# A change to a kernel

A Trainium2 kernel in Tile. Each change is traced through the code before it is run; then its result is given, and at the end why.

## The inputs

From the reference program:

~~~python
D_MODEL = 1024
BATCH = 1
SEQ = 2048
DEPTH = 1
DEC_BATCH = 1
DEC_SEQ = 64
PAST_LEN = 512
CHUNK = 64
LEFT_CHUNKS = 8
WINDOW_ROWS = LEFT_CHUNKS * CHUNK
BAND = (LEFT_CHUNKS + 1) * CHUNK
D_MIX = D_MODEL
W_A = D_MIX // 2
H_A = 8
DH_A = W_A // H_A
W_B = D_MIX - W_A
H_B = 4
DK_B = W_B // H_B
DV_B = W_B // H_B
REL_CLIP = 128
GLA_BLOCK = 16
EPS = 1e-6
ATTN_SCALE = DH_A ** -0.5
NEG_INF = -1e30
N_IN = 4 * W_A + 4 * W_B
SPLITS = [W_A, 2 * W_A, 3 * W_A, 4 * W_A, 4 * W_A + W_B, 4 * W_A + 2 * W_B, 4 * W_A + 3 * W_B]
kernel_name = 'hymba_chunkattn_hgrn2_stream_step'
_drawn_inputs = setup_inputs
def setup_inputs(seed: int = 0) -> dict:
    key = jax.random.key(seed)
    ks = jax.random.split(key, 12)
    f32 = jnp.float32
    R = min(WINDOW_ROWS, PAST_LEN)
    return {
        'x_prompt': jax.random.normal(ks[0], (BATCH, SEQ, D_MODEL), f32),
        'x_sample': jax.random.normal(ks[1], (DEC_BATCH, DEC_SEQ, D_MODEL), f32),
        'cache_attn_k': jax.random.normal(ks[2], (DEPTH, DEC_BATCH, R, H_A, DH_A), f32),
        'cache_attn_v': jax.random.normal(ks[3], (DEPTH, DEC_BATCH, R, H_A, DH_A), f32),
        'state_hgrn': 0.5 * jax.random.normal(ks[4], (DEPTH, DEC_BATCH, H_B, DK_B, DV_B), f32),
        'ln_in_g': 1.0 + 0.02 * jax.random.normal(ks[5], (DEPTH, D_MODEL), f32),
        'w_in': jax.random.normal(ks[6], (DEPTH, D_MODEL, N_IN), f32) * D_MODEL ** -0.5,
        'rel_bias': 0.1 * jax.random.normal(ks[7], (DEPTH, H_A, 2 * REL_CLIP + 1), f32),
        'lb_gamma': 0.1 * jax.random.normal(ks[8], (DEPTH + 1, W_B), f32),
        'hg_norm_g': 1.0 + 0.02 * jax.random.normal(ks[9], (DEPTH, H_B, DV_B), f32),
        'w_out': jax.random.normal(ks[10], (DEPTH, D_MIX, D_MODEL), f32) * D_MIX ** -0.5,
        'ln_f_g': 1.0 + 0.02 * jax.random.normal(ks[11], (D_MODEL,), f32),
    }
def setup_inputs(seed=0):
    import zlib
    import numpy as np
    out = dict(_drawn_inputs(seed))
    spreads = {}
    factors = {'cache_attn_k': 2.909, 'rel_bias': 8.0, 'hg_norm_g': 7.435, 'ln_f_g': 2.821}
    for name, (base, spread) in spreads.items():
        noise = np.random.default_rng([zlib.crc32(name.encode()), seed]).standard_normal(out[name].shape)
        drawn = base * np.exp(spread * noise) if base else spread * noise
        out[name] = __import__('jax').numpy.asarray(drawn.astype(out[name].dtype))
    for name, factor in factors.items():
        out[name] = (out[name] * factor).astype(out[name].dtype)
    return out
~~~

## The kernel

This version passes the check below. Parts that the changes do not touch are left out, as marked.

~~~python
from contextlib import ExitStack
import concourse.bass as bass
import concourse.tile as tile
from concourse import mybir
from concourse.masks import make_identity
from concourse._compat import with_exitstack
F32 = mybir.dt.float32
F32R = mybir.dt.float32r
U32 = mybir.dt.uint32
AF = mybir.ActivationFunctionType
ALU = mybir.AluOpType
PSUM = bass.MemoryType.PSUM
DRAM = bass.MemoryType.DRAM
P = 128
D = 1024
KT = D // P
SEQ = 2048
DEC = 64
WIN = 512
NPAIR = 4
NHB = 4
EPS = 1e-6
WBUFS = 2
RAWB = 2
XNB = 3
ACCB = 2
TRB = 2
BIG = 1e30
SUPER = [
    (0, 768, [(0, 384), (384, 384)]),
    (768, 768, [(0, 384), (384, 384)]),
    (1536, 576, [(0, 256), (256, 320)]),
]
@with_exitstack
def hymba_step(
# ... lines 36 to 41 left out
    state_in,
    ln_in_g,
    w_in,
    rel_rev,
# ... lines 46 to 57 left out
):
# ... lines 59 to 63 left out
    sp = nc.sync
    act.preload_act_table_set("natural_log_exp_and_others")
    cst = ctx.enter_context(tc.tile_pool(name="cst", bufs=1))
    wk = ctx.enter_context(tc.tile_pool(name="wk", bufs=2))
    dr = ctx.enter_context(tc.tile_pool(name="dr", bufs=1, space=DRAM))
    ps = ctx.enter_context(tc.tile_pool(name="ps", bufs=2, space=PSUM))
    uid = [0]
    def T(pool_, shape, dt, tag, **kw):
        uid[0] += 1
        return pool_.tile(list(shape), dt, tag=tag, name=f"{tag}_{uid[0]}", **kw)
    def psum(tag, shape=(P, 512), bufs=None):
        return T(ps, shape, F32, tag, bufs=bufs)
    def acc_ps():
        return psum("acc", bufs=ACCB)
    def s_ps():
        return psum("s", (P, 2, 512), bufs=1)
    def tr_ps():
        return psum("tr", bufs=TRB)
    def pv_ps():
        return psum("pv", bufs=1)
    def f32(ap):
        return ap.bitcast(F32)
    ident = T(cst, [P, P], F32, "ident")
    make_identity(nc, ident)
    flip = T(cst, [P, P], F32, "flip")
    ones = T(cst, [P, P], F32, "ones")
    mask = T(cst, [P, P], U32, "mask")
    eps_t = T(cst, [P, 1], F32, "eps")
    pool.memset(eps_t, EPS)
    one_t = T(cst, [P, 1], F32, "one")
    pool.memset(one_t, 1.0)
    reset = T(cst, [P, 384], F32, "reset")
    asb = [T(cst, [P, P], F32, f"asb{i}") for i in range(3)]
    g_norm = T(cst, [P, NHB], F32, "gnorm")
    lb = T(cst, [P, NHB], F32, "lb")
    oml = T(cst, [P, NHB], F32, "oml")
    st_p = [T(cst, [P, P], F32, f"stp{h}") for h in range(NHB)]
    st_s = T(cst, [P, NHB, P], F32, "sts")
    def late_constants():
        pool.memset(ones, 1.0)
        maskf = T(cst, [P, P], F32, "maskf")
        pool.memset(maskf, 1.0)
        pool.affine_select(out=maskf, in_=maskf, pattern=[[1, P]], compare_op=ALU.is_ge, fill=0.0,
                           base=0, channel_multiplier=-1)
        dve.tensor_copy(mask, maskf)
        pool.memset(flip, 1.0)
        pool.affine_select(out=flip, in_=flip, pattern=[[1, P]], compare_op=ALU.is_equal, fill=0.0,
                           base=-(P - 1), channel_multiplier=1)
        pool.memset(reset, 1.0)
        pool.memset(reset.rearrange("p (b t) -> p b t", t=32)[:, :, 0:1], 0.0)
        for a in asb:
            pool.memset(a, 0.0)
        sp.dma_start(g_norm, hg_norm_g)
        lbg = T(cst, [P, 2, NHB], F32, "lbg")
        sp.dma_start(lbg, lb_gamma)
        lmx = T(cst, [P, NHB], F32, "lmx")
        le = T(cst, [P, 2, NHB], F32, "le")
        dve.tensor_tensor(lmx, lbg[:, 0], lbg[:, 1], ALU.max)
        for i in range(2):
            dve.tensor_sub(le[:, i], lbg[:, i], lmx)
        act.activation(le, le, AF.Exp)
        dve.tensor_add(lmx, le[:, 0], le[:, 1])
        dve.reciprocal(lmx, lmx)
        dve.tensor_mul(lb, le[:, 0], lmx)
        dve.tensor_scalar(oml, lb, -1.0, 1.0, ALU.mult, ALU.add)
        sp.dma_start(st_s, state_in.rearrange("h k v -> k h v"))
    mixd = [T(dr, [8, P, n], F32, f"mixd{i}") for i, (_, n, _) in enumerate(SUPER)]
    carry = [[T(dr, [P, 5, 512], F32, f"carry{s}_{p}") for p in range(NPAIR)] for s in range(2)]
    biasd = [T(dr, [P, 2, 640], F32, f"biasd{p}") for p in range(NPAIR)]
    def load_bias(sb, p):
# ... lines 134 to 138 left out
        sp.dma_start(win, bass.AP(rel_rev.tensor, 2 * p * 383, [[1, P], [383, 2], [1, 256]]))
        far = T(wk, [P, 2], F32, "far", bufs=1)
        sp.dma_start(far, bass.AP(rel_rev.tensor, 2 * p * 383, [[0, P], [383, 2]]))
        pw = acc_ps()
        pe.matmul(pw, flip, win.rearrange("p h c -> p (h c)"), start=True, stop=True)
        for h in range(2):
            dve.tensor_scalar(nb[:, h, 0:384], reset, 0.0, far[:, h : h + 1], ALU.mult, ALU.subtract)
        dve.tensor_scalar(nb[:, :, 384:640], pw.rearrange("p (h c) -> p h c", h=2), -1.0, None, ALU.mult)
        dve.memset(nb[64:128, :, 0:64], BIG)
        dve.memset(nb[0:64, :, 576:640], BIG)
        sp.dma_start(biasd[p], nb)
        return nb
    pa = ctx.enter_context(tc.tile_pool(name="pa", bufs=1))
    px = ctx.enter_context(tc.tile_pool(name="px", bufs=1))
    stkG = ExitStack()
    pg = stkG.enter_context(tc.tile_pool(name="pg", bufs=1, side="right"))
    g_in = T(px, [P, D], F32, "gin")
    sp.dma_start(g_in, ln_in_g.rearrange("(o d) -> o d", o=1).broadcast_to([P, D]))
    def rstd_of(ss, rows, n):
        r = T(wk, [P, 1], F32, "rstd", bufs=4)
        act.activation(r[:rows], ss[:rows], AF.Ln, bias=eps_t[:rows], scale=1.0 / n)
        act.activation(r[:rows], r[:rows], AF.Exp, scale=-0.5)
        return r
    def x_rows(tok, rows):
        if tok < SEQ:
            return x_prompt[tok : tok + rows, :]
        return x_sample[tok - SEQ : tok - SEQ + rows, :]
    def x_steps(sb, i, xt):
        t0, n, blocks = SUPER[sb]
        off, bn = blocks[i]
        xs = []
        def step(c):
            if not xs:
                xs.append(T(px, [P, KT, 384], F32R, "xh", bufs=2))
                xs.append(T(px, [P, KT, 384], F32R, "xl", bufs=2))
                xt.append((xs[0], xs[1], off, bn))
            xh, xl = xs
            rows = min(P, bn - c)
            xn = T(px, [P, D], F32, "xn", bufs=XNB)
            sp.dma_start(xn[:rows], x_rows(t0 + off + c, rows))
            junk = T(px, [P, D], mybir.dt.bfloat16, "junk", bufs=1)
            ss = T(wk, [P, 1], F32, "ss", bufs=4)
            act.activation(junk[:rows], xn[:rows], AF.Square, accum_out=ss[:rows])
            r = rstd_of(ss, rows, D)
            dve.scalar_tensor_tensor(xn[:rows], xn[:rows], r[:rows], g_in[:rows], ALU.mult, ALU.mult)
            for half in range(2):
                pt = acc_ps()
                for j in range(4):
                    kt = half * 4 + j
                    pe.transpose(pt[:, j * P : j * P + rows], xn[:rows, kt * P : (kt + 1) * P],
                                 ident[:rows, :rows])
                src = pt.rearrange("p (j t) -> p j t", t=P)[:, :, :rows]
                dh = xh[:, half * 4 : half * 4 + 4, c : c + rows]
                dl = xl[:, half * 4 : half * 4 + 4, c : c + rows]
                act.copy(dh, src)
                dve.tensor_sub(dl, src, f32(dh))
        return [lambda c=c: step(c) for c in range(0, bn, P)]
    def load_w(nt):
        wh = T(px, [P, KT, P], F32R, "wh", bufs=WBUFS)
        wl = T(px, [P, KT, P], F32R, "wl", bufs=WBUFS)
        raw = T(px, [P, KT, P], F32, "wraw", bufs=RAWB)
        sp.dma_start(raw, w_in[nt].rearrange("p (k n) -> p k n", k=KT))
        act.copy(wh, raw)
        pool.tensor_sub(wl, raw, f32(wh))
        return wh, wl
    def project(nt, xt, evac):
        wh, wl = load_w(nt)
        for xh, xl, off, bn in xt:
            acc = acc_ps()
            for kt in range(KT):
                for i, (w, x) in enumerate(((wh, xh), (wh, xl), (wl, xh))):
                    pe.matmul(acc[:, :bn], w[:, kt, :], x[:, kt, :bn],
                              start=(kt == 0 and i == 0), stop=(kt == KT - 1 and i == 2))
            evac(acc[:, :bn], off, bn)
            if between:
                between.pop(0)()
    between = []
    def parts(xt, split):
        if split is None:
            yield xt
            return
        for i, steps in enumerate(split):
            between.extend(steps)
            yield [xt[i]]
            while between:
                between.pop(0)()
    def sigmoid(dst, src, bn):
        act.activation(dst, src, AF.Exp, scale=-1.0)
        act.activation(dst, dst, AF.Ln, bias=one_t)
        act.activation(dst, dst, AF.Exp, scale=-1.0)
    def split_k(src, kd, kl, c0, n):
        act.copy(kd[0:64, 0, c0 : c0 + n], src[0:64])
        act.copy(kd[64:128, 1, c0 : c0 + n], src[64:128])
        dve.tensor_sub(kl[0:64, c0 : c0 + n], src[0:64], f32(kd[0:64, 0, c0 : c0 + n]))
        dve.tensor_sub(kl[64:128, c0 : c0 + n], src[64:128], f32(kd[64:128, 1, c0 : c0 + n]))
        dve.tensor_copy(kd[64:128, 0, c0 : c0 + n], kd[0:64, 0, c0 : c0 + n])
        dve.tensor_copy(kd[0:64, 1, c0 : c0 + n], kd[64:128, 1, c0 : c0 + n])
    def split_v(src, v, t0, nt, rows):
        s4 = src.rearrange("p t (h d) -> p t h d", h=2)
        dh = v[:rows, t0 : t0 + nt, 0::3, :]
        act.copy(dh, s4)
        dve.tensor_sub(v[:rows, t0 : t0 + nt, 1:3, :], s4, f32(dh))
    def proj_a(sb, p, xt, split=None):
        t0, n, _ = SUPER[sb]
        q = T(pa, [P, 2, 768], F32R, "q", bufs=2)
        kd = T(pa, [P, 2, 1280], F32R, "kd")
        kl = T(pa, [P, 1280], F32R, "kl")
        v = T(pa, [P, 10, 4, 64], F32R, "v")
        sg = T(pa, [P, 768], F32, "sga", bufs=2)
        last = sb == len(SUPER) - 1
        if sb:
# ... lines 250 to 252 left out
            sp.dma_start(f32(v[:, 0:4].rearrange("p t s d -> p (t s d)")),
                         cd[:, 3:5, :].rearrange("p a c -> p (a c)"))
        def ev_q(acc, off, bn):
            c = slice(off, off + bn)
            act.activation(q[0:64, 0, c], acc[0:64], AF.Copy, scale=-0.125)
            act.activation(q[64:128, 1, c], acc[64:128], AF.Copy, scale=-0.125)
            dve.scalar_tensor_tensor(q[64:128, 0, c], acc[0:64], -0.125, f32(q[0:64, 0, c]),
                                     ALU.mult, ALU.subtract)
            dve.scalar_tensor_tensor(q[0:64, 1, c], acc[64:128], -0.125, f32(q[64:128, 1, c]),
                                     ALU.mult, ALU.subtract)
        def ev_k(acc, off, bn):
            split_k(acc, kd, kl, 512 + off, bn)
            if last:
                kn = T(wk, [P, 384], F32, "vT", bufs=2)
                act.copy(kn[:, :bn], acc)
                to_rows(kn, off, bn, nk_prompt, nk_sample, None)
        def to_rows(src, off, bn, out_p, out_s, v_):
            pt = acc_ps()
            nt = (bn + P - 1) // P
# ... lines 272 to 275 left out
            for a, b, rows in ((0, full, P), (full, nt, bn - full * P)):
# ... lines 277 to 281 left out
                if out_p is not None:
# ... lines 283 to 289 left out
                    else:
                        sp.dma_start(out_s[:, p * P : (p + 1) * P], st[:rows, 0])
        def ev_v(acc, off, bn):
            vt = T(wk, [P, 384], F32, "vT", bufs=2)
            act.copy(vt[:, :bn], acc)
            to_rows(vt, off, bn, nv_prompt if last else None, nv_sample if last else None, v)
        def ev_g(acc, off, bn):
            sig = T(wk, [P, 384], F32, "sig", bufs=2)
            sigmoid(sig[:, :bn], acc, bn)
            dve.tensor_mul(sg[:, off : off + bn], sig[:, :bn], acc)
        bias = load_bias(sb, p)
# ... lines 301 to 312 left out
    def softmax_rows(h, q, kd, kl, bias, qc, rows, spans, bcol, nk):
        sps = s_ps()
        hs = slice(0, 64) if h == 0 else slice(64, 128)
        for i, (k0, kn) in enumerate(spans):
            pe.matmul(sps[:rows, i, :kn], q[:, h, qc : qc + rows], kd[:, h, k0 : k0 + kn], start=True, stop=False)
        for i, (k0, kn) in enumerate(spans):
            pe.matmul(sps[:rows, i, :kn], q[hs, h, qc : qc + rows], kl[hs, k0 : k0 + kn], start=False, stop=True)
        s = T(wk, [P, 640], F32, "s", bufs=2)
        nm = T(wk, [P, 2], F32, "nm", bufs=4)
        if len(spans) == 1 or spans[0][1] == spans[1][1]:
            ns, kn = len(spans), spans[0][1]
            dve.tensor_tensor_reduce(
                s[:rows, :nk].rearrange("p (a c) -> p a c", a=ns), sps[:rows, :ns, :kn],
                bias[:rows, h, bcol : bcol + nk].rearrange("p (a c) -> p a c", a=ns),
                1.0, 3e38, ALU.add, ALU.min, nm[:rows, 0:1])
        else:
            c0 = 0
            for i, (k0, kn) in enumerate(spans):
                dve.tensor_tensor_reduce(s[:rows, c0 : c0 + kn], sps[:rows, i, :kn],
                                         bias[:rows, h, bcol + c0 : bcol + c0 + kn],
                                         1.0, 3e38, ALU.add, ALU.min, nm[:rows, i : i + 1])
                c0 += kn
            dve.tensor_tensor(nm[:rows, 0:1], nm[:rows, 0:1], nm[:rows, 1:2], ALU.min)
        sm = T(wk, [P, 1], F32, "sm", bufs=4)
        pr = T(wk, [P, 640], F32, "pr", bufs=2)
        act.activation(pr[:rows, :nk], s[:rows, :nk], AF.Exp, bias=nm[:rows, 0:1], scale=-1.0,
                       accum_out=sm[:rows])
        dve.reciprocal(sm[:rows], sm[:rows])
        pool.tensor_tensor(pr[:rows, :nk], pr[:rows, :nk], sm[:rows].to_broadcast([rows, nk]), ALU.mult)
        return pr
    def finish_pv(h, pv, ol, qn):
        if h == 0:
            act.copy(ol[0:64, :qn], pv[64:128, :qn])
            dve.tensor_add(ol[0:64, :qn], ol[0:64, :qn], pv[0:64, :qn])
        else:
            act.copy(ol[64:128, :qn], pv[0:64, :qn])
            dve.tensor_add(ol[64:128, :qn], ol[64:128, :qn], pv[64:128, :qn])
    def vcols(v, t, h, rows):
        return v[:rows, t, 2 * h : 2 * h + 2, :].rearrange("p s d -> p (s d)")
    def pv_group(h, v, items, qn):
        pv = pv_ps()
        groups, cur, used = [], [], 0
        for it in items:
            w = sum(x[2] for x in it[2])
            if used + w > 512:
                groups.append(cur)
                cur, used = [], 0
            cur.append((it, used))
            used += w
        groups.append(cur)
        first = True
        nmm = 2 * len(items)
        k = 0
        for g in groups:
            pt = tr_ps()
            wid = 0
            krows = max(it[1] for it, _ in g)
            for it, off in g:
                t, kr, qs = it
                o = off
                for pr, c, rows, qo in qs:
                    pe.transpose(pt[:kr, o : o + rows], pr[:rows, c : c + kr], ident[:rows, :rows])
                    o += rows
                wid = o
            ph = T(wk, [P, 512], F32R, "ph", bufs=2)
            pl = T(wk, [P, 512], F32R, "pl", bufs=2)
            if all(it[1] == krows for it, _ in g):
                pieces = [(krows, 0, wid)]
            else:
                pieces = [(it[1], off, off + sum(x[2] for x in it[2])) for it, off in g]
            for kr, a, b in pieces:
                act.copy(ph[:kr, a:b], pt[:kr, a:b])
                dve.tensor_sub(pl[:kr, a:b], pt[:kr, a:b], f32(ph[:kr, a:b]))
            for it, off in g:
                t, kr, qs = it
                w = sum(x[2] for x in qs)
                q0 = qs[0][3]
                for src in (ph, pl):
                    pe.matmul(pv[:, q0 : q0 + w], vcols(v, t, h, kr), src[:kr, off : off + w],
                              start=(k == 0), stop=(k == nmm - 1))
                    k += 1
        return pv
    def proc_a(sb, p, data):
        q, kd, kl, v, sg, bias = data
        t0, n, _ = SUPER[sb]
        npr = min(n, SEQ - t0)
        for g0 in range(0, npr, 256):
            mix = T(wk, [P, 256], F32, "mixa", bufs=2)
            for h in range(2):
                prs = []
                for b in range(2):
                    blk = (t0 + g0) // P + b
                    nk = min(5, blk + 1) * P
                    qc = g0 + b * P
                    kend = 512 + qc + P
                    k0 = kend - nk
                    if nk == 640:
                        spans = [(k0, 320), (k0 + 320, 320)]
                    else:
                        spans = [(k0, nk)]
                    prs.append((softmax_rows(h, q, kd, kl, bias, qc, P, spans, 640 - nk, nk), nk))
                b0 = (t0 + g0) // P
                kt_lo = max(0, b0 - 4)
                items = []
                def piece(kt, b):
                    pr, nk = prs[b]
                    first = b0 + b + 1 - nk // P
                    return (pr, (kt - first) * P, P, b * P)
                base = t0 // P - 4
                full = [kt for kt in range(max(0, b0 - 3), b0 + 1)]
                for kt in full:
                    items.append((kt - base, P, [piece(kt, 0), piece(kt, 1)]))
                if b0 - 4 >= 0:
                    items.append((b0 - 4 - base, P, [piece(b0 - 4, 0)]))
                items.append((b0 + 1 - base, P, [piece(b0 + 1, 1)]))
                pv = pv_group(h, v, items, 256)
                finish_pv(h, pv, mix, 256)
            pool.tensor_mul(mix, mix, sg[:, g0 : g0 + 256])
            sp.dma_start(mixd[sb][p, :, g0 : g0 + 256], mix)
        if npr < n:
            sample_a(sb, p, data, npr)
    def sample_a(sb, p, data, c0):
        q, kd, kl, v, sg, bias = data
        ck = T(wk, [P, 4, P], F32, "ck", bufs=1)
        sp.dma_start(ck, cache_k[:, p * P : (p + 1) * P].rearrange("(t q) d -> q t d", q=P))
        pt = tr_ps()
        for j in range(4):
            pe.transpose(pt[:, j * P : (j + 1) * P], ck[:, j, :], ident)
        split_k(pt, kd, kl, 0, 512)
        cv = T(wk, [P, 4, P], F32, "ck", bufs=1)
        sp.dma_start(cv, cache_v[:, p * P : (p + 1) * P].rearrange("(t q) d -> q t d", q=P))
        split_v(cv, v, 0, 4, P)
        mix = T(wk, [P, 256], F32, "mixa", bufs=2)
        for h in range(2):
            pr = softmax_rows(h, q, kd, kl, bias, c0, DEC, [(0, 512), (512 + c0, DEC)], 0, 576)
            items = [(t, P, [(pr, t * P, DEC, 0)]) for t in range(4)]
            items.append((4 + c0 // P, DEC, [(pr, 512, DEC, 0)]))
            pv = pv_group(h, v, items, DEC)
            finish_pv(h, pv, mix, DEC)
        pool.tensor_mul(mix[:, :DEC], mix[:, :DEC], sg[:, c0 : c0 + DEC])
        sp.dma_start(mixd[sb][p, :, c0 : c0 + DEC], mix[:, :DEC])
    def proj_g(sb, h, xt, split=None):
        qs = T(pg, [P, 768], F32, "gq", bufs=1)
        kk = T(pg, [P, 768], F32, "gk", bufs=1)
        bc = T(pg, [P, 768], F32, "gb", bufs=1)
        iv = T(pg, [P, 6, P], F32, "gi", bufs=1)
        sg = T(pg, [P, 768], F32, "gg", bufs=1)
        def ev_f(acc, off, bn):
            c = slice(off, off + bn)
            f = T(wk, [P, 384], F32, "sig", bufs=2)
            sigmoid(f[:, :bn], acc, bn)
            dve.tensor_scalar(f[:, :bn], f[:, :bn], oml[:, h : h + 1], lb[:, h : h + 1], ALU.mult, ALU.add)
            dve.tensor_scalar(kk[:, c], f[:, :bn], -1.0, 1.0, ALU.mult, ALU.add)
            act.activation(f[:, :bn], f[:, :bn], AF.Ln)
            dve.tensor_tensor_scan(bc[:, c], reset[:, :bn], f[:, :bn], 0.0, ALU.mult, ALU.add)
        def ev_q(acc, off, bn):
            sig = T(wk, [P, 384], F32, "sig", bufs=2)
            sigmoid(sig[:, :bn], acc, bn)
            dve.tensor_mul(qs[:, off : off + bn], sig[:, :bn], acc)
        def ev_i(acc, off, bn):
            it = T(wk, [P, 384], F32, "vT", bufs=2)
            act.copy(it[:, :bn], acc)
            pt = acc_ps()
            full = bn // P
            for j in range((bn + P - 1) // P):
                r = min(P, bn - j * P)
                pe.transpose(pt[:r, j * P : (j + 1) * P], it[:, j * P : j * P + r], ident)
            t = off // P
            act.copy(iv[:, t : t + full, :], pt[:, : full * P].rearrange("p (t d) -> p t d", d=P))
            if bn % P:
                r = bn % P
                act.copy(iv[:r, t + full, :], pt[:r, full * P : (full + 1) * P])
        def ev_g(acc, off, bn):
            sig = T(wk, [P, 384], F32, "sig", bufs=2)
            sigmoid(sig[:, :bn], acc, bn)
            dve.tensor_mul(sg[:, off : off + bn], sig[:, :bn], acc)
        for part in parts(xt, split):
            project(20 + h, part, ev_f)
            project(16 + h, part, ev_q)
            project(24 + h, part, ev_i)
            project(28 + h, part, ev_g)
        return qs, kk, bc, iv, sg
    batch_no = [0]
    def proc_g(sb, h, data):
        qs, kk, bc, iv, sg = data
        t0, n, blocks = SUPER[sb]
        for off, bn in blocks:
            nb = bn // 32
            c = slice(off, off + bn)
            b3 = bc[:, c].rearrange("p (b t) -> p b t", t=32)
            def tmp(tag):
                return T(pg, [P, 384], F32, tag, bufs=1)
            def v3(t):
                return t[:, :bn].rearrange("p (b t) -> p b t", t=32)
# ... lines 507 to 523 left out
            E = v3(eb)[:, :, 31]
# ... lines 525 to 563 left out
            for i, (cc, nbk, smp) in enumerate(chunks):
# ... lines 565 to 567 left out
                S = st_s[:, h] if smp else st_p[h]
                A = asb[batch_no[0] % 3]
# ... lines 570 to 579 left out
                pe.transpose(pg_[:w, 128:256], kh[:, cc : cc + w], ident)
                kn = T(pg, [P, P], F32, "kn", bufs=2)
                dve.copy_predicated(A[:w, :w], mask[:w, :w], pg_[:w, :w])
                act.copy(kn[:w], pg_[:w, 128:256])
                pe.matmul(pg_[:, 256:384], kn[:w], iv[:w, ti, :], start=True, stop=True)
                if not zero:
                    pe.matmul(pg_[:, 384 : 384 + w], S, qh[:, cc : cc + w], start=True, stop=False)
                pe.matmul(pg_[:, 384 : 384 + w], iv[:w, ti, :], A[:w, :w], start=zero, stop=True)
                if zero:
                    dve.tensor_copy(S, pg_[:, 256:384])
                else:
                    dve.scalar_tensor_tensor(S, S, et[:, i : i + 1], pg_[:, 256:384], ALU.mult, ALU.add)
                act.copy(ob[:, cc : cc + w], pg_[:, 384 : 384 + w])
                if smp:
                    sp.dma_start(ns_sample[h], S)
                elif t0 + off + cc + P == SEQ:
                    sp.dma_start(ns_prompt[h], S)
            o2 = tmp("q0")
            act.activation(o2[:, :bn], ob[:, :bn], AF.Square)
            pn = psum("g", bufs=1)
            pe.matmul(pn[:, :bn], ones, o2[:, :bn], start=True, stop=True)
            rs = tmp("k0")
            act.activation(rs[:, :bn], pn[:, :bn], AF.Ln, bias=eps_t, scale=1.0 / P)
            act.activation(rs[:, :bn], rs[:, :bn], AF.Exp, scale=-0.5)
            og = T(pg, [P, 384], F32, "og", bufs=1)
            dve.scalar_tensor_tensor(og[:, :bn], ob[:, :bn], g_norm[:, h : h + 1], rs[:, :bn], ALU.mult, ALU.mult)
            pool.tensor_mul(og[:, :bn], og[:, :bn], sg[:, c])
            sp.dma_start(mixd[sb][4 + h, :, c], og[:, :bn])
    def load_wo(kt, hi, lo):
        raw = T(px, [P, D], F32, "xn", bufs=XNB)
        sp.dma_start(raw, w_out[kt * P : (kt + 1) * P, :])
        act.copy(hi, raw)
        (dve if kt % 2 else pool).tensor_sub(lo, raw, f32(hi))
        return hi, lo
    def load_wo_three(kts):
        hi = T(px, [P, KT, 384], F32R, "xh", bufs=2).rearrange("p k n -> p (k n)")
        lo = T(px, [P, KT, 384], F32R, "xl", bufs=2).rearrange("p k n -> p (k n)")
        return [load_wo(kt, hi[:, i * D : (i + 1) * D], lo[:, i * D : (i + 1) * D]) for i, kt in enumerate(kts)]
    def out_phase(wo, sb):
        t0, n, _ = SUPER[sb]
        for c in range(0, n, P):
            rows = min(P, n - c)
            tok = t0 + c
            mr = T(px, [P, KT, P], F32, "wraw", bufs=RAWB)
            sp.dma_start(mr[:, :, :rows], mixd[sb][:, :, c : c + rows].rearrange("f p t -> p f t"))
            xr = T(px, [P, D], F32, "xn", bufs=XNB)
            sp.dma_start(xr[:rows], x_rows(tok, rows))
            mh = T(px, [P, KT, P], F32R, "wh", bufs=WBUFS)
            ml = T(px, [P, KT, P], F32R, "wl", bufs=WBUFS)
            act.copy(mh[:, :, :rows], mr[:, :, :rows])
            dve.tensor_sub(ml[:, :, :rows], mr[:, :, :rows], f32(mh[:, :, :rows]))
            for half in range(2):
                hs = slice(half * 512, half * 512 + 512)
                acc = acc_ps()
                for kt in range(KT):
                    wh, wl = wo[kt]
                    for i, (m, w) in enumerate(((mh, wh), (ml, wh), (mh, wl))):
                        pe.matmul(acc[:rows], m[:, kt, :rows], w[:, hs],
                                  start=(kt == 0 and i == 0), stop=(kt == KT - 1 and i == 2))
                dve.tensor_add(xr[:rows, hs], xr[:rows, hs], acc[:rows])
            junk = T(px, [P, D], mybir.dt.bfloat16, "junk", bufs=1)
            ss = T(wk, [P, 1], F32, "ss", bufs=4)
            act.activation(junk[:rows], xr[:rows], AF.Square, accum_out=ss[:rows])
            r = rstd_of(ss, rows, D)
            dve.scalar_tensor_tensor(xr[:rows], xr[:rows], r[:rows], g_in[:rows], ALU.mult, ALU.mult)
            if tok < SEQ:
                sp.dma_start(y_prompt[tok : tok + rows, :], xr[:rows])
            else:
                sp.dma_start(y_sample, xr[:rows])
    nsb = len(SUPER)
    xt, nxt = [], []
    for step in x_steps(0, 0, xt):
        step()
    late_constants()
    for sb in range(nsb):
        last = sb == nsb - 1
        for g in range(4):
            if g == 0:
                dg = proj_g(sb, g, xt, [x_steps(sb, 1, xt), []])
            else:
                dg = proj_g(sb, g, xt)
            proc_g(sb, g, dg)
            if last and g == 3:
                stkG.close()
                sp.dma_start(g_in, ln_f_g.rearrange("(o d) -> o d", o=1).broadcast_to([P, D]))
                pw = ctx.enter_context(tc.tile_pool(name="pw", bufs=1, side="right"))
                wo = [load_wo(kt, T(pw, [P, D], F32R, f"woh{kt}"), T(pw, [P, D], F32R, f"wol{kt}"))
                      for kt in range(3)]
                da = proj_a(sb, g, xt, [[], []])
                wo += load_wo_three(range(3, 6))
                wo += load_wo_three(range(6, 8))
            elif g == 3:
                da = proj_a(sb, g, xt, [[], x_steps(sb + 1, 0, nxt)])
                xt, nxt = nxt, []
            else:
                da = proj_a(sb, g, xt)
            proc_a(sb, g, da)
    for sb in range(nsb):
        out_phase(wo, sb)
_INS = ['x_prompt', 'x_sample', 'cache_attn_k', 'cache_attn_v', 'state_hgrn', 'ln_in_g', 'w_in',
        'rel_bias', 'lb_gamma', 'hg_norm_g', 'w_out', 'ln_f_g']
_OUTS = [((2048, 1024), 'float32'), ((64, 1024), 'float32'), ((512, 512), 'float32'), ((512, 512), 'float32'),
         ((4, 128, 128), 'float32'), ((64, 512), 'float32'), ((64, 512), 'float32'), ((4, 128, 128), 'float32')]
_SHAPES = [(1, 2048, 1024), (1, 64, 1024), (1, 1, 512, 8, 64), (1, 1, 512, 8, 64), (1, 1, 4, 128, 128),
# ... lines 684 to 707 left out
def kernel(**inputs):
# ... lines 709 to 715 left out
    for name in _INS:
        a = _np.ascontiguousarray(_layout(name, _np.asarray(inputs[name])))
        arrays[f"in_{name}_dram"] = a
        args.append(nc.dram_tensor(f"in_{name}_dram", a.shape, _mybir.dt.from_np(a.dtype), kind="ExternalInput").ap())
    for i, (shape, dtype) in enumerate(_OUTS):
        dt = _mybir.dt.from_np(_np.dtype(dtype))
        args.append(nc.dram_tensor(f"out_{i}_dram", shape, dt, kind="ExternalOutput").ap())
# ... lines 723 to 727 left out
~~~

## The check

Each version is built for the chip and then run in the instruction-level simulator with its race detector on. The run must end, and the outputs must be finite and agree with the reference within bounds. A version can fail by a data race, a semaphore race, a deadlock, NaN or inf, wrong values, a read of memory that it has not written, or a refusal by the build. The simulator fills memory that was never written with NaN and refuses most reads of bytes that still belong to an earlier tile. Tile gives a tile its slot at its first write; tiles of one tag take their slots in the order in which the code first writes them, while other ready work may be reordered; a deadlock over slots is found when the kernel is built. The race detector takes semaphore waits and drains, with what follows from them, as order. Queue order serves between TensorE's matmuls and transposes, except in the row-tile case below; on another engine it does not order a compute instruction's write after an earlier compute instruction's read, whatever the distance. It also counts as data races, when nothing orders them, two engines on one PSUM bank and 32-partition quadrant, reads included; two matmuls from different row tiles of one tiling mode into one bank and quadrant; and two Pool instructions in which different Q7 cores both read or both write the same 16 partitions, the cores being counted from each operand's start partition. A wait on an engine's compute instruction covers its earlier compute instructions. Most reads of SBUF or PSUM bytes last written under another tensor's name are refused, padding included.

## Change 1, to the kernel above

~~~diff
--- before.py
+++ after.py
@@ -26,6 +26,10 @@
 ACCB = 2
 TRB = 2
 BIG = 1e30
+XTAG = [["tr", "tr"], ["s", "acc"], ["s", "acc"]]
+WARM = [14, 4, 4]
+FIRST_TAGS = ["tr", "s", "tr"]
+FIRST_POOL = [0, 0, 0]
 SUPER = [
     (0, 768, [(0, 384), (384, 384)]),
     (768, 768, [(0, 384), (384, 384)]),
@@ -86,13 +90,14 @@
     ident = T(cst, [P, P], F32, "ident")
     make_identity(nc, ident)
     flip = T(cst, [P, P], F32, "flip")
-    ones = T(cst, [P, P], F32, "ones")
+    ones = T(cst, [P, P], F32R, "ones")
     mask = T(cst, [P, P], U32, "mask")
     eps_t = T(cst, [P, 1], F32, "eps")
     pool.memset(eps_t, EPS)
     one_t = T(cst, [P, 1], F32, "one")
     pool.memset(one_t, 1.0)
     reset = T(cst, [P, 384], F32, "reset")
+    zeros = T(cst, [P, DEC], F32, "zeros")
     asb = [T(cst, [P, P], F32, f"asb{i}") for i in range(3)]
     g_norm = T(cst, [P, NHB], F32, "gnorm")
     lb = T(cst, [P, NHB], F32, "lb")
@@ -100,15 +105,16 @@
     st_p = [T(cst, [P, P], F32, f"stp{h}") for h in range(NHB)]
     st_s = T(cst, [P, NHB, P], F32, "sts")
     def late_constants():
-        pool.memset(ones, 1.0)
-        maskf = T(cst, [P, P], F32, "maskf")
+        maskf = asb[0]
         pool.memset(maskf, 1.0)
+        dve.tensor_copy(ones, maskf)
         pool.affine_select(out=maskf, in_=maskf, pattern=[[1, P]], compare_op=ALU.is_ge, fill=0.0,
                            base=0, channel_multiplier=-1)
         dve.tensor_copy(mask, maskf)
         pool.memset(flip, 1.0)
         pool.affine_select(out=flip, in_=flip, pattern=[[1, P]], compare_op=ALU.is_equal, fill=0.0,
                            base=-(P - 1), channel_multiplier=1)
+        pool.memset(zeros, 0.0)
         pool.memset(reset, 1.0)
         pool.memset(reset.rearrange("p (b t) -> p b t", t=32)[:, :, 0:1], 0.0)
         for a in asb:
@@ -153,7 +159,8 @@
     stkG = ExitStack()
     pg = stkG.enter_context(tc.tile_pool(name="pg", bufs=1, side="right"))
     g_in = T(px, [P, D], F32, "gin")
-    sp.dma_start(g_in, ln_in_g.rearrange("(o d) -> o d", o=1).broadcast_to([P, D]))
+    def load_gain(g):
+        sp.dma_start(g_in, g.rearrange("(o d) -> o d", o=1).broadcast_to([P, D]))
     def rstd_of(ss, rows, n):
         r = T(wk, [P, 1], F32, "rstd", bufs=4)
         act.activation(r[:rows], ss[:rows], AF.Ln, bias=eps_t[:rows], scale=1.0 / n)
@@ -176,20 +183,31 @@
             rows = min(P, bn - c)
             xn = T(px, [P, D], F32, "xn", bufs=XNB)
             sp.dma_start(xn[:rows], x_rows(t0 + off + c, rows))
+            if t0 + off + c == 0:
+                load_gain(ln_in_g)
             junk = T(px, [P, D], mybir.dt.bfloat16, "junk", bufs=1)
             ss = T(wk, [P, 1], F32, "ss", bufs=4)
             act.activation(junk[:rows], xn[:rows], AF.Square, accum_out=ss[:rows])
             r = rstd_of(ss, rows, D)
-            dve.scalar_tensor_tensor(xn[:rows], xn[:rows], r[:rows], g_in[:rows], ALU.mult, ALU.mult)
-            for half in range(2):
-                pt = acc_ps()
-                for j in range(4):
-                    kt = half * 4 + j
-                    pe.transpose(pt[:, j * P : j * P + rows], xn[:rows, kt * P : (kt + 1) * P],
+            eng = pool if t0 + off == 0 and FIRST_POOL[c // P] else dve
+            eng.scalar_tensor_tensor(xn[:rows], xn[:rows], r[:rows], g_in[:rows], ALU.mult, ALU.mult)
+            tag = XTAG[sb][i]
+            first = t0 + off == 0
+            if first:
+                tag = FIRST_TAGS[c // P]
+            if tag == "s":
+                ptiles = [(0, 8, s_ps().rearrange("p h c -> p (h c)"))]
+            else:
+                ptiles = [(k0, k0 + 4, None) for k0 in (0, 4)]
+            for k0, k1, pt in ptiles:
+                if pt is None:
+                    pt = acc_ps() if tag == "acc" else psum(tag, bufs={"g": 1, "tr": TRB, "pv": 1}[tag])
+                for kt in range(k0, k1):
+                    pe.transpose(pt[:, (kt - k0) * P : (kt - k0) * P + rows], xn[:rows, kt * P : (kt + 1) * P],
                                  ident[:rows, :rows])
                 src = pt.rearrange("p (j t) -> p j t", t=P)[:, :, :rows]
-                dh = xh[:, half * 4 : half * 4 + 4, c : c + rows]
-                dl = xl[:, half * 4 : half * 4 + 4, c : c + rows]
+                dh = xh[:, k0:k1, c : c + rows]
+                dl = xl[:, k0:k1, c : c + rows]
                 act.copy(dh, src)
                 dve.tensor_sub(dl, src, f32(dh))
         return [lambda c=c: step(c) for c in range(0, bn, P)]
@@ -333,6 +351,8 @@
                                          1.0, 3e38, ALU.add, ALU.min, nm[:rows, i : i + 1])
                 c0 += kn
             dve.tensor_tensor(nm[:rows, 0:1], nm[:rows, 0:1], nm[:rows, 1:2], ALU.min)
+        return softmax_exp(s, nm, rows, nk)
+    def softmax_exp(s, nm, rows, nk):
         sm = T(wk, [P, 1], F32, "sm", bufs=4)
         pr = T(wk, [P, 640], F32, "pr", bufs=2)
         act.activation(pr[:rows, :nk], s[:rows, :nk], AF.Exp, bias=nm[:rows, 0:1], scale=-1.0,
@@ -341,16 +361,20 @@
         pool.tensor_tensor(pr[:rows, :nk], pr[:rows, :nk], sm[:rows].to_broadcast([rows, nk]), ALU.mult)
         return pr
     def finish_pv(h, pv, ol, qn):
-        if h == 0:
-            act.copy(ol[0:64, :qn], pv[64:128, :qn])
-            dve.tensor_add(ol[0:64, :qn], ol[0:64, :qn], pv[0:64, :qn])
-        else:
-            act.copy(ol[64:128, :qn], pv[0:64, :qn])
-            dve.tensor_add(ol[64:128, :qn], ol[64:128, :qn], pv[64:128, :qn])
+        hs, ls = (slice(0, 64), slice(64, 128)) if h == 0 else (slice(64, 128), slice(0, 64))
+        act.copy(ol[hs, :qn], pv[ls, 0, :qn])
+        for i in range(2):
+            dve.tensor_add(ol[hs, :qn], ol[hs, :qn], pv[hs, i, :qn])
+    def split_p(pt, pieces):
+        ph = T(wk, [P, 2, 512], F32R, "ph", bufs=2)
+        for kr, a, b in pieces:
+            act.copy(ph[:kr, 0, a:b], pt[:kr, a:b])
+            dve.tensor_sub(ph[:kr, 1, a:b], pt[:kr, a:b], f32(ph[:kr, 0, a:b]))
+        return ph
     def vcols(v, t, h, rows):
         return v[:rows, t, 2 * h : 2 * h + 2, :].rearrange("p s d -> p (s d)")
     def pv_group(h, v, items, qn):
-        pv = pv_ps()
+        pv = pv_ps().rearrange("p (s q) -> p s q", s=2)
         groups, cur, used = [], [], 0
         for it in items:
             w = sum(x[2] for x in it[2])
@@ -360,13 +384,11 @@
             cur.append((it, used))
             used += w
         groups.append(cur)
-        first = True
-        nmm = 2 * len(items)
         k = 0
         for g in groups:
             pt = tr_ps()
             wid = 0
-            krows = max(it[1] for it, _ in g)
+            krows = g[0][0][1]
             for it, off in g:
                 t, kr, qs = it
                 o = off
@@ -374,23 +396,14 @@
                     pe.transpose(pt[:kr, o : o + rows], pr[:rows, c : c + kr], ident[:rows, :rows])
                     o += rows
                 wid = o
-            ph = T(wk, [P, 512], F32R, "ph", bufs=2)
-            pl = T(wk, [P, 512], F32R, "pl", bufs=2)
-            if all(it[1] == krows for it, _ in g):
-                pieces = [(krows, 0, wid)]
-            else:
-                pieces = [(it[1], off, off + sum(x[2] for x in it[2])) for it, off in g]
-            for kr, a, b in pieces:
-                act.copy(ph[:kr, a:b], pt[:kr, a:b])
-                dve.tensor_sub(pl[:kr, a:b], pt[:kr, a:b], f32(ph[:kr, a:b]))
+            ph = split_p(pt, [(krows, 0, wid)])
             for it, off in g:
                 t, kr, qs = it
                 w = sum(x[2] for x in qs)
                 q0 = qs[0][3]
-                for src in (ph, pl):
-                    pe.matmul(pv[:, q0 : q0 + w], vcols(v, t, h, kr), src[:kr, off : off + w],
-                              start=(k == 0), stop=(k == nmm - 1))
-                    k += 1
+                pe.matmul(pv[:, :, q0 : q0 + w], vcols(v, t, h, kr), ph[:kr, :, off : off + w],
+                          start=(k == 0), stop=(k == len(items) - 1))
+                k += 1
         return pv
     def proc_a(sb, p, data):
         q, kd, kl, v, sg, bias = data
@@ -442,13 +455,44 @@
         cv = T(wk, [P, 4, P], F32, "ck", bufs=1)
         sp.dma_start(cv, cache_v[:, p * P : (p + 1) * P].rearrange("(t q) d -> q t d", q=P))
         split_v(cv, v, 0, 4, P)
+        spans = [(0, 512), (512 + c0, DEC)]
+        sps = s_ps()
+        s = T(wk, [P, 640], F32, "s", bufs=2)
+        nm = T(wk, [P, 2], F32, "nm", bufs=4)
+        z = c0 + DEC
+        dve.tensor_copy(q[:, :, z : z + DEC], zeros.unsqueeze(1).to_broadcast([P, 2, DEC]))
+        dve.tensor_copy(q[:, 1, z + DEC : z + 2 * DEC], f32(q[:, 1, c0 : c0 + DEC]))
+        for i, (k0, kn) in enumerate(spans):
+            for h in range(2):
+                pe.matmul(sps[:, i, :kn], q[:, h, (c0, z)[h] : (c0, z)[h] + P],
+                          kd[:, h, k0 : k0 + kn], start=(h == 0), stop=False)
+        for i, (k0, kn) in enumerate(spans):
+            for h in range(2):
+                hs = slice(64 * h, 64 * h + 64)
+                pe.matmul(sps[:, i, :kn], q[hs, h, (c0, z)[h] : (c0, z)[h] + P], kl[hs, k0 : k0 + kn], start=False, stop=(h == 1))
+        for h in range(2):
+            hs = slice(64 * h, 64 * h + 64)
+            for i, kn in enumerate((512, DEC)):
+                dve.tensor_tensor_reduce(s[hs, i * 512 : i * 512 + kn], sps[hs, i, :kn],
+                                         bias[hs, h, 64 * h + i * 512 : 64 * h + i * 512 + kn],
+                                         1.0, 3e38, ALU.add, ALU.min, nm[hs, i : i + 1])
+        dve.tensor_tensor(nm[:, 0:1], nm[:, 0:1], nm[:, 1:2], ALU.min)
+        pr = softmax_exp(s, nm, P, 576)
+        pt = tr_ps()
+        for j in range(4):
+            pe.transpose(pt[:, j * P : (j + 1) * P], pr[:, j * P : (j + 1) * P], ident)
+        p5 = tr_ps()
+        pe.transpose(p5[:DEC, :P], pr[:, 512:576], ident)
+        ps_ = [split_p(pt, [(P, 0, 512)]), split_p(p5, [(DEC, 0, P)])]
         mix = T(wk, [P, 256], F32, "mixa", bufs=2)
+        pv = pv_ps().rearrange("p (h s q) -> p h s q", h=2, s=2)[:, :, :, :DEC]
         for h in range(2):
-            pr = softmax_rows(h, q, kd, kl, bias, c0, DEC, [(0, 512), (512 + c0, DEC)], 0, 576)
-            items = [(t, P, [(pr, t * P, DEC, 0)]) for t in range(4)]
-            items.append((4 + c0 // P, DEC, [(pr, 512, DEC, 0)]))
-            pv = pv_group(h, v, items, DEC)
-            finish_pv(h, pv, mix, DEC)
+            for j in range(5):
+                kr = P if j < 4 else DEC
+                cc = (j % 4) * P + h * DEC
+                pe.matmul(pv[:, h], vcols(v, j if j < 4 else 4 + c0 // P, h, kr), ps_[j // 4][:kr, :, cc : cc + DEC],
+                          start=(j == 0), stop=(j == 4))
+            finish_pv(h, pv[:, h], mix, DEC)
         pool.tensor_mul(mix[:, :DEC], mix[:, :DEC], sg[:, c0 : c0 + DEC])
         sp.dma_start(mixd[sb][p, :, c0 : c0 + DEC], mix[:, :DEC])
     def proj_g(sb, h, xt, split=None):
@@ -594,10 +638,14 @@
                     sp.dma_start(ns_sample[h], S)
                 elif t0 + off + cc + P == SEQ:
                     sp.dma_start(ns_prompt[h], S)
-            o2 = tmp("q0")
+            o2, o2l = T(pg, [P, 384], F32R, "q0"), T(pg, [P, 384], F32R, "q1")
+            of = tmp("k1")
             act.activation(o2[:, :bn], ob[:, :bn], AF.Square)
+            pool.tensor_mul(of[:, :bn], ob[:, :bn], ob[:, :bn])
+            dve.tensor_sub(o2l[:, :bn], of[:, :bn], f32(o2[:, :bn]))
             pn = psum("g", bufs=1)
-            pe.matmul(pn[:, :bn], ones, o2[:, :bn], start=True, stop=True)
+            pe.matmul(pn[:, :bn], ones, o2[:, :bn], start=True, stop=False)
+            pe.matmul(pn[:, :bn], ones, o2l[:, :bn], start=False, stop=True)
             rs = tmp("k0")
             act.activation(rs[:, :bn], pn[:, :bn], AF.Ln, bias=eps_t, scale=1.0 / P)
             act.activation(rs[:, :bn], rs[:, :bn], AF.Exp, scale=-0.5)
@@ -617,7 +665,10 @@
         return [load_wo(kt, hi[:, i * D : (i + 1) * D], lo[:, i * D : (i + 1) * D]) for i, kt in enumerate(kts)]
     def out_phase(wo, sb):
         t0, n, _ = SUPER[sb]
-        for c in range(0, n, P):
+        tiles = list(range(0, n, P))
+        if n % P:
+            tiles = tiles[-1:] + tiles[:-1]
+        for c in tiles:
             rows = min(P, n - c)
             tok = t0 + c
             mr = T(px, [P, KT, P], F32, "wraw", bufs=RAWB)
@@ -627,28 +678,55 @@
             mh = T(px, [P, KT, P], F32R, "wh", bufs=WBUFS)
             ml = T(px, [P, KT, P], F32R, "wl", bufs=WBUFS)
             act.copy(mh[:, :, :rows], mr[:, :, :rows])
-            dve.tensor_sub(ml[:, :, :rows], mr[:, :, :rows], f32(mh[:, :, :rows]))
+            if rows == P:
+                dve.tensor_sub(ml, mr, f32(mh))
+            else:
+                dve.tensor_sub(mh[:, :, rows : 2 * rows], mr[:, :, :rows], f32(mh[:, :, :rows]))
+            sq = []
+            def square(hs):
+                junk = T(px, [P, D], mybir.dt.bfloat16, "junk", bufs=1)
+                sq.append(T(wk, [P, 1], F32, "ss", bufs=4))
+                act.activation(junk[:rows, :512], xr[:rows, hs], AF.Square, accum_out=sq[-1][:rows])
             for half in range(2):
                 hs = slice(half * 512, half * 512 + 512)
                 acc = acc_ps()
-                for kt in range(KT):
-                    wh, wl = wo[kt]
-                    for i, (m, w) in enumerate(((mh, wh), (ml, wh), (mh, wl))):
-                        pe.matmul(acc[:rows], m[:, kt, :rows], w[:, hs],
-                                  start=(kt == 0 and i == 0), stop=(kt == KT - 1 and i == 2))
+                if rows == P:
+                    mm = [(m[:, kt, :], w[:, hs]) for kt, (wh, wl) in enumerate(wo)
+                          for m, w in ((mh, wh), (ml, wh), (mh, wl))]
+                    for i, (m, w) in enumerate(mm):
+                        pe.matmul(acc, m, w, start=(i == 0), stop=(i == len(mm) - 1))
+                    dve.tensor_add(xr[:, hs], xr[:, hs], acc)
+                    square(hs)
+                    continue
+                for kt, (wh, wl) in enumerate(wo):
+                    last = kt == KT - 1
+                    if last:
+                        pe.matmul(acc[:rows], mh[:, kt, :rows], wl[:, hs], start=False, stop=False)
+                    pe.matmul(acc[: 2 * rows], mh[:, kt, : 2 * rows], wh[:, hs], start=(kt == 0), stop=last)
+                    if not last:
+                        pe.matmul(acc[:rows], mh[:, kt, :rows], wl[:, hs], start=False, stop=False)
+                lo = T(wk, [P, 640], F32, "s", bufs=2)
+                act.copy(lo[:rows, :512], acc[rows : 2 * rows])
                 dve.tensor_add(xr[:rows, hs], xr[:rows, hs], acc[:rows])
-            junk = T(px, [P, D], mybir.dt.bfloat16, "junk", bufs=1)
-            ss = T(wk, [P, 1], F32, "ss", bufs=4)
-            act.activation(junk[:rows], xr[:rows], AF.Square, accum_out=ss[:rows])
-            r = rstd_of(ss, rows, D)
-            dve.scalar_tensor_tensor(xr[:rows], xr[:rows], r[:rows], g_in[:rows], ALU.mult, ALU.mult)
-            if tok < SEQ:
-                sp.dma_start(y_prompt[tok : tok + rows, :], xr[:rows])
-            else:
-                sp.dma_start(y_sample, xr[:rows])
+                dve.tensor_add(xr[:rows, hs], xr[:rows, hs], lo[:rows, :512])
+                square(hs)
+            b0 = T(wk, [P, 1], F32, "ss", bufs=4)
+            dve.tensor_scalar(b0[:rows], sq[0][:rows], 1.0 / D, EPS, ALU.mult, ALU.add)
+            r = T(wk, [P, 1], F32, "rstd", bufs=4)
+            act.activation(r[:rows], sq[1][:rows], AF.Ln, bias=b0[:rows], scale=1.0 / D)
+            act.activation(r[:rows], r[:rows], AF.Exp, scale=-0.5)
+            y = y_prompt[tok : tok + rows, :] if tok < SEQ else y_sample
+            end = sb == len(SUPER) - 1 and c == tiles[-1]
+            for a, b in ((0, 512), (512, D)) if end else ((0, D),):
+                dve.scalar_tensor_tensor(xr[:rows, a:b], xr[:rows, a:b], r[:rows], g_in[:rows, a:b],
+                                         ALU.mult, ALU.mult)
+                sp.dma_start(y[:, a:b], xr[:rows, a:b])
     nsb = len(SUPER)
     xt, nxt = [], []
-    for step in x_steps(0, 0, xt):
+    spin = psum("g", bufs=1)
+    for i, step in enumerate(x_steps(0, 0, xt)):
+        for _ in range(WARM[i]):
+            pe.matmul(spin[:, :P], ident, ident, start=True, stop=True)
         step()
     late_constants()
     for sb in range(nsb):
@@ -661,13 +739,13 @@
             proc_g(sb, g, dg)
             if last and g == 3:
                 stkG.close()
-                sp.dma_start(g_in, ln_f_g.rearrange("(o d) -> o d", o=1).broadcast_to([P, D]))
+                load_gain(ln_f_g)
                 pw = ctx.enter_context(tc.tile_pool(name="pw", bufs=1, side="right"))
-                wo = [load_wo(kt, T(pw, [P, D], F32R, f"woh{kt}"), T(pw, [P, D], F32R, f"wol{kt}"))
-                      for kt in range(3)]
                 da = proj_a(sb, g, xt, [[], []])
-                wo += load_wo_three(range(3, 6))
-                wo += load_wo_three(range(6, 8))
+                wo = load_wo_three(range(0, 3))
+                wo += load_wo_three(range(3, 5))
+                wo += [load_wo(kt, T(pw, [P, D], F32R, f"woh{kt}"), T(pw, [P, D], F32R, f"wol{kt}"))
+                       for kt in range(5, 8)]
             elif g == 3:
                 da = proj_a(sb, g, xt, [[], x_steps(sb + 1, 0, nxt)])
                 xt, nxt = nxt, []
~~~

### Trace

1. The diff, hunk by hunk.
 - New tables `XTAG`, `WARM`, `FIRST_TAGS`, `FIRST_POOL`.
 - `ones` becomes F32R, `zeros` [P,64] is added, and `maskf` becomes `asb[0]`.
 - The load of `g_in` moves into `load_gain`, called from the first x step.
 - `x_steps` picks PSUM tag "tr", "s" or "acc".
 - `softmax_exp` is split off `softmax_rows`.
 - `finish_pv`, `split_p` and `pv_group` use a two-plane pv bank and `ph` [P,2,512].
 - `sample_a` scores both heads in one `s_ps` tile.
 - `proc_g` splits the square into `o2`/`o2l` over tags q0, q1, k1.
 - `out_phase` runs the 64-row tile first, stacks hi/lo in `mh`, and computes the norm in halves.
 - `spin` warm-up matmuls use tag "g".
 - Weight loads `wo` come after `proj_a`.

2. Constants. `pool.memset(maskf, 1.0)`, then `dve.tensor_copy(ones, maskf)`, then `affine_select` in place, `mask`, and `for a in asb: pool.memset(a, 0.0)`. These are all accesses to one named tile, so Tile records the read-before-write edges between Pool and Vector. `ones` is exactly 1.0 in F32R. `zeros` is written by Pool before any sample work. Nothing is left unwritten.

3. Is `g_in` written before its first read? For sb 0, block 0, c=0 the condition `t0 + off + c == 0` holds, so the DMA is traced before `eng.scalar_tensor_tensor`. `FIRST_POOL` is all 0, so `eng` is Vector. Later, `load_gain(ln_f_g)` is traced after every x step. The order is closed by those calls.

4. PSUM banks: acc 2, tr 2, s 2, pv 1, g 1, which makes 8. In `x_steps`, tag "s" gives 1024 columns: kt 0..3 in bank 0 and 4..7 in bank 1, each transpose 128 wide. `src` then has 8 groups matching `xh[:, 0:8]`. With "tr", two tiles of four are used. `x_steps(0,0)` has c = 0, 128, 256, so `WARM[i]` and `FIRST_TAGS` have enough entries. `spin` is written only by TensorE and never read. The counts fit.

5. `pv_group`. Output `pv[:, :, q0:q0+w]` is at most 2×256 = 512 fp32, one bank. The first item is a full kt with w=256, so `start` comes once, with the widest write. At b0=0 the items are (kt 0, w 256) and (kt 1, w 128, q0 128). Later writes have `start=False` and add onto set bits. The moving operand `ph[:kr, :, off:off+w]` has the same [2,w] shape. All prompt items have kr=128, so `krows = g[0][0][1]` is right. `finish_pv` copies plane 0 of the other half, then adds planes 0 and 1 of its own half. The old sum had hi·hi+lo·hi in both halves, each V half times (hi+lo) of p. Plane 1 of the other half (V lo × p lo) is dropped, which is negligible.

6. `sample_a` columns. Here sb=2, n=576, npr=512, so c0=512 and z=576. Zeros go to q columns 576:640 in both planes; q[:,1,640:704] receives head 1. Stationary for h=0 is q[:,0,512:640] = [head 0, zeros]; for h=1 it is q[:,1,576:704] = [zeros, head 1]. Width 768 holds 704. Every column is written. Numerically, rows 0:64 get head 0 and rows 64:128 head 1.

7. Bias. Head 1 rows 64:128 read columns 64:576 and 576:640, against old rows 0:64, columns 0:512 and 512:576. The window slides by 64 in both directions, and the BIG blocks [64:128, 0:64] and [0:64, 576:640] are avoided. The deciding win/far lines are partly left out, but the printed source steps one element per partition, consistent with a function of column minus row.

8. Score matmuls in `sample_a`. First loop: K=128, i=0 h=0 start, h=1 add; then i=1 likewise. These are full-row matmuls, so queue order serves. Second loop: `hs = slice(64 * h, 64 * h + 64)` with `q[hs, h, ...]` and `kl[hs, k0 : k0 + kn]`, out `sps[:, i, :kn]`.
 - i=0 h=0: operands on partitions 0:64, row tile at 0, output bank 0 of `sps`, partitions 0:128, 512 columns.
 - i=0 h=1: operands on partitions 64:128, row tile at 64, same bank, same partitions, same 512 columns.
 - i=1 h=0: row tile 0, bank 1, 64 columns; i=1 h=1: row tile 64, bank 1, the same 64 columns.
 Does anything order h=0 before h=1? Both are TensorE instructions issued back to back with no reader between them. The Trainium skill's PSUM page says that different row tiles may not access one PSUM bank at the same time and that software must synchronise them; two such writes raise the collision or give silently wrong sums. Tile gives only queue order between two TensorE instructions on a bank, which does not suffice across row tiles.

9. Did the former code have the same pair? There `softmax_rows` ran per head: its K=64 matmuls for one h all used the same `hs`, and the next head took a fresh `s_ps()` slot with bufs=1, released only after the Vector reductions. Those releases put a wait between row tile 0 and row tile 64. The change removes that tile boundary, and the wait goes with it. Could an unrelated wait fall between the two? Their operands `q`, `kl` are ready: `split_k` has written both halves of `kl`, and the first loop has already waited on `q`. A first wait for `kl` falls on the first K=64 matmul or covers Vector writes only; it would order producers against TensorE, not h=0's matmul against h=1's. The suspicion stands, in both banks.

10. Rest of `sample_a`. `p5` is [64,128]; `split_p(p5, [(DEC, 0, P)])` covers the reads at cc = 0 and 64. The pv matmuls mix K=128 and K=64, the latter always at row 0, so no two distinct row tiles of one mode meet. Head 1's `start` clears bits only after head 0's group has finished, and data is kept.

11. `proc_g`: `o2` is the rounded square, `o2l` the remainder, both K=128 F32R matmuls with F32R `ones`. Tags q0, q1, k1 have their other users in left-out lines, so their widths cannot be checked here.

12. `out_phase`, rows=64: `mh[:, :, 64:128]` holds lo; acc rows 0:64 get hi·wh plus hi·wl, and rows 64:128 get lo·wh. The first matmul has `start=(kt == 0)` over all 128 partitions, and the last also writes all 128. ACT shifts rows 64:128 into `lo`. `b0` = ss0/D + EPS gives the same norm. `wo` has 3+2+3 = 8 entries in order; two xh and two xl slots are reused after `proj_a`'s last reads, as many as before. No slot cycle shows.

13. Weighing: sizes, banks, zeros and arithmetic hold in the printed lines. One fault remains, on every schedule: adjacent K=64 matmuls from row tiles 0 and 64 write the same `sps` bank and quadrants with nothing but queue order between them. The forecast is that the race detector reports a PSUM data race in the new `sample_a`.

Verdict before the run: it fails with a data race (chance of passing: 4 in 100).

### Result

The version failed with a data race.

~~~text
PsumBankConflict: PSUM bank conflict (core 0): PE WRITE(s_2218_10433) and the earlier PE WRITE(s_2218_10433) both use PSUM bank 3, partitions 0-31, and nothing orders them: the earlier instruction is PE instruction #5380 and engine PE is only synchronized with PE instructions through #5364. PSUM collision: two Tensor Engine matmuls from different row tiles (stationary operands at SBUF partitions 0 and 64, tiling mode 64x128) write the same PSUM bank quadrant (partitions 0-127 and 0-127) without ordering. The PE array runs different row tiles of one tiling mode concurrently; on trn2 this is NRT error 1004 (PSUM_COLLISION) at 4 or more fp32 columns per matmul and silently wrong sums at 1-2 columns.
Prior Instruction I-10442 :  PE Matmult out=[dt.float32@s_2218_10433_set:[[1024, 128], [1, 512]]] in=[dt.float32r@kl_2105_9870_set:[[1280, 64], [1, 512]], dt.float32r@q_2103_9868_set+512:[[1536, 64], [1, 128]]] start_tensor_calc=False stop_tensor_calc=False tile_size=(64, 128) tile_position=(0, 0) 
Current Instruction I-10443 :  PE Matmult out=[dt.float32@s_2218_10433_set:[[1024, 128], [1, 512]]] in=[dt.float32r@kl_2105_9870_set+81920:[[1280, 64], [1, 512]], dt.float32r@q_2103_9868_set+99648:[[1536, 64], [1, 128]]] start_tensor_calc=False stop_tensor_calc=True tile_size=(64, 128) tile_position=(64, 0) 
~~~

## Trying a fix

Steps 8 and 9 found this: I-10442 is the h=0 and I-10443 the h=1 `kl` matmul at `kn` 512, tile positions (0, 0) and (64, 0), both on bank 3 of `s_2218_10433`. One K=128 product with a block-diagonal stationary serves both spans; `q` plane 0, columns 640:768, is spare.

~~~diff
--- before.py
+++ after.py
@@ -463,4 +463,9 @@
         dve.tensor_copy(q[:, :, z : z + DEC], zeros.unsqueeze(1).to_broadcast([P, 2, DEC]))
         dve.tensor_copy(q[:, 1, z + DEC : z + 2 * DEC], f32(q[:, 1, c0 : c0 + DEC]))
+        d = z + DEC
+        for h in range(2):
+            hs = slice(64 * h, 64 * h + 64)
+            dve.tensor_copy(q[:, 0, d + h * DEC : d + (h + 1) * DEC], zeros)
+            dve.tensor_copy(q[hs, 0, d + h * DEC : d + (h + 1) * DEC], f32(q[hs, h, c0 : c0 + DEC]))
         for i, (k0, kn) in enumerate(spans):
             for h in range(2):
@@ -468,7 +473,5 @@
                           kd[:, h, k0 : k0 + kn], start=(h == 0), stop=False)
         for i, (k0, kn) in enumerate(spans):
-            for h in range(2):
-                hs = slice(64 * h, 64 * h + 64)
-                pe.matmul(sps[:, i, :kn], q[hs, h, (c0, z)[h] : (c0, z)[h] + P], kl[hs, k0 : k0 + kn], start=False, stop=(h == 1))
+            pe.matmul(sps[:, i, :kn], q[:, 0, d : d + P], kl[:, k0 : k0 + kn], start=False, stop=True)
         for h in range(2):
             hs = slice(64 * h, 64 * h + 64)
~~~

Every score matmul in `sample_a` now has K=128, so no two row tiles meet in either bank. The off-diagonal blocks are zero, which keeps each head's 64 output rows equal to the former sum. Columns 640:768 end exactly at the width 768, and no printed line uses plane 0 there. The remaining risk is a fault in the later code, chiefly `out_phase`, that the first error kept from running; its printed arithmetic appears sound. Chance of passing: 90 in 100.

The patched version passed the check.

The run confirms that the patch cures the fault and that the later lines, `out_phase` among them, pass; the patched version was not run on a chip. It gives up the two heads' separate K=64 low-part matmuls for four Vector copies. "no printed line uses plane 0 there" holds only for the n=576 `q` tile that `sample_a` takes: where n is 768, `ev_q` fills columns 640:768.

## Why change 1 failed

The deciding rule is on the Trainium skill's PSUM page, and the check states it too: queue order does not separate different row tiles of one tiling mode in one bank and quadrant. Before change 1, `softmax_rows` took a new `s_ps()` with `bufs=1` per head, so the next head waited for the Vector reductions. A chip would meet the fault too (not run): the skill page gives error 1004 at 4 or more columns, and these have 512 and 64.

The trace in hindsight. Step 8 decided it: it named both operand start partitions, the shared bank and the 512 and 64 columns. Step 9 rightly named the lost protection, the per-head `s_ps()` slot. Step 5 is wrong that the old sum had hi·hi+lo·hi in both halves: with p named first, that fits the half with V hi, and the half with V lo had hi·lo+lo·lo. It names the dropped term rightly. Step 7 rested partly on left-out lines of `load_bias`, and step 11 left the other users of q0, q1 and k1 open. The patched version keeps those parts and passes, so under this check both doubts are settled.

To carry over. When heads that had separate PSUM tiles are merged into one accumulation, list the SBUF start partitions of every matmul with K below 128 into that bank. Two different row tiles of one tiling mode that write the same quadrant of it need a cure, such as a wait or an explicit drain between them, a bank each, or becoming one K=128 matmul with a zero-padded, block-diagonal stationary operand.
